# A change to a kernel

A Trainium2 kernel in raw Bass for eight cores. Each change is traced through the code before it is run; then its result is given, and at the end why.

## The inputs

From the reference program:

~~~python
D_MODEL = 2048
BATCH = 1
SEQ = 512
DEPTH = 1
N_MEM = 256
HEAD_DIM = 128
GDN_HEADS = 8
SB_HEADS = 4
MEM_HEADS = 4
GDN_WIDTH = GDN_HEADS * HEAD_DIM
SB_WIDTH = SB_HEADS * HEAD_DIM
MEM_WIDTH = MEM_HEADS * HEAD_DIM
MIX_WIDTH = GDN_WIDTH + SB_WIDTH + MEM_WIDTH
IN_COLS = 4 * GDN_WIDTH + 2 * GDN_HEADS + 3 * SB_WIDTH + MEM_WIDTH
CONV_WIDTH = 4
GDN_CHUNK = 64
SB_BLOCK = 128
PEER_HEADS = 8
PEER_N_KEYS = 128
PEER_N_EXPERTS = PEER_N_KEYS * PEER_N_KEYS
PEER_TOPK = 16
PEER_D_HALF = 128
PEER_D_QUERY = 2 * PEER_D_HALF
PEER_TOKEN_BLOCK = 128
DEEPNORM_ALPHA = (2 * DEPTH) ** 0.25
DEEPNORM_BETA = (8 * DEPTH) ** -0.25
LN_EPS = 1e-5
RMS_EPS = 1e-6
kernel_name = 'hybrid_gdn_stickbreak_mem_peer_deepnorm'
_drawn_inputs = setup_inputs
def setup_inputs(seed: int = 0) -> dict:
    key = jax.random.key(seed)
    ks = jax.random.split(key, 32)
    f32 = jnp.float32
    L = DEPTH
    def nrm(k, shape, scale):
        return jax.random.normal(k, shape, f32) * scale
    def gain(k, shape):
        return 1.0 + 0.02 * jax.random.normal(k, shape, f32)
    def bias(k, shape):
        return 0.02 * jax.random.normal(k, shape, f32)
    dt = jnp.exp(jax.random.uniform(ks[6], (L, GDN_HEADS), f32, math.log(1e-3), math.log(1e-1)))
    return {
        'x': nrm(ks[0], (BATCH, SEQ, D_MODEL), 1.0),
        'mem': nrm(ks[1], (BATCH, N_MEM, D_MODEL), 1.0),
        'ln_emb_w': gain(ks[2], (D_MODEL,)),
        'ln_emb_b': bias(ks[3], (D_MODEL,)),
        'w_in': nrm(ks[4], (L, D_MODEL, IN_COLS), D_MODEL ** -0.5),
        'conv_w': nrm(ks[5], (L, CONV_WIDTH, 3 * GDN_WIDTH), CONV_WIDTH ** -0.5),
        'a_log': jnp.log(jax.random.uniform(ks[7], (L, GDN_HEADS), f32, 1.0, 16.0)),
        'dt_bias': dt + jnp.log(-jnp.expm1(-dt)),
        'gdn_norm_w': gain(ks[8], (L, HEAD_DIM)),
        'sb_norm_w': gain(ks[9], (L, SB_WIDTH)),
        'mem_norm_w': gain(ks[10], (L, MEM_WIDTH)),
        'ln_mem_w': gain(ks[11], (L, D_MODEL)),
        'ln_mem_b': bias(ks[12], (L, D_MODEL)),
        'w_mem_kv': nrm(ks[13], (L, D_MODEL, 2 * MEM_WIDTH), D_MODEL ** -0.5),
        'w_out': nrm(ks[14], (L, MIX_WIDTH, D_MODEL), MIX_WIDTH ** -0.5 * DEEPNORM_BETA),
        'ln1_w': gain(ks[15], (L, D_MODEL)),
        'ln1_b': bias(ks[16], (L, D_MODEL)),
        'peer_wq': nrm(ks[17], (L, D_MODEL, PEER_HEADS * PEER_D_QUERY), D_MODEL ** -0.5),
        'peer_keys1': nrm(ks[18], (L, PEER_N_KEYS, PEER_D_HALF), PEER_D_HALF ** -0.5),
        'peer_keys2': nrm(ks[19], (L, PEER_N_KEYS, PEER_D_HALF), PEER_D_HALF ** -0.5),
        'peer_u': nrm(ks[20], (L, PEER_N_EXPERTS, D_MODEL), D_MODEL ** -0.5),
        'peer_v': nrm(ks[21], (L, PEER_N_EXPERTS, D_MODEL), DEEPNORM_BETA),
        'ln2_w': gain(ks[22], (L, D_MODEL)),
        'ln2_b': bias(ks[23], (L, D_MODEL)),
    }
def setup_inputs(seed=0):
    import zlib
    import numpy as np
    out = dict(_drawn_inputs(seed))
    spreads = {}
    factors = {'gdn_norm_w': 3.017,
     'sb_norm_w': 3.048,
     'mem_norm_w': 2.969,
     'ln2_w': 2.826,
     'ln2_b': 2.879}
    for name, (base, spread) in spreads.items():
        noise = np.random.default_rng([zlib.crc32(name.encode()), seed]).standard_normal(out[name].shape)
        drawn = base * np.exp(spread * noise) if base else spread * noise
        out[name] = __import__('jax').numpy.asarray(drawn.astype(out[name].dtype))
    for name, factor in factors.items():
        out[name] = (out[name] * factor).astype(out[name].dtype)
    return out
~~~

## The kernel

This version passes the check below. Parts that the changes do not touch are left out, as marked.

~~~python
from contextlib import ExitStack, contextmanager
import numpy as np
import concourse.bass as bass
from concourse import mybir
F32 = mybir.dt.float32
F32R = mybir.dt.float32r
U32 = mybir.dt.uint32
ALU = mybir.AluOpType
ACT = mybir.ActivationFunctionType
AX_X = mybir.AxisListType.X
CORES = 8
P = 128
T = 512
OWN = T // CORES
# ... lines 15 to 17 left out
D = 2048
KD = D // P
M = 256
MB = M // P
GH, SH, MH = 8, 4, 4
# ... lines 23 to 31 left out
STEPS = PH * PICKS
UNIT = 2048
COLS = 512
DB = D // COLS
KQ = UNIT // COLS
# ... lines 37 to 47 left out
SV_UNIT, KT_UNIT, SQ_UNIT, MQ_UNIT = (0, 11, 12, 15), (6, 10, 13, 14), (1, 2, 3, 4), (5, 7, 8, 9)
U_Q, U_K, U_V, U_Z = range(4)
UNITS_MEM, UNITS_ATT, UNITS_GDN, UNITS_OUT, UNITS_Q = 2 * MH, 4 * SH, 4 * GH, DB * HEADS // KQ, 2 * PH
EARLY_HEADS = [*range(GH, HEADS), *range(GH - 1)]
EARLY_BLOCKS = DB * len(EARLY_HEADS)
# ... lines 53 to 75 left out
EARLY_X, EDGED = KD - 2, 12
assert len(SLOT) == UNITS
EARLIER = [[b for b in range(c) if SLOT[b] == SLOT[c]] for c in range(UNITS)]
SPLIT_MM, PLAIN_MM = 3 * KD, KD
HI_RING = 4
MIX = [(b, term) for b in range(EARLY_BLOCKS) for term in (range(2) if IS_SPLIT[OUT0 + b // KQ] else (None,))]
# ... lines 82 to 116 left out
class Core:
    def __init__(self, nc, ctx, dram):
# ... lines 119 to 126 left out
        self.ident = sb("ident", [P, P])
# ... lines 128 to 131 left out
        self.both = sb("both", [P, P])
        self.real, self.real_edge = sb("real", [P, TB]), sb("real_edge", [P, CORES - 1, PAD])
        self.o_last = sb("o_last", [P, HALVES, OWN])
        self.h1 = sb("h1", [P, D])
        self.raw, self.mix_lo = over("w_raw", "w_lo_in_place", [P, RAW, UNIT])
        self.bank = ctx.enter_context(nc.psum_tensor("bank", [P, 8, 512], F32))
# ... lines 138 to 161 left out
    def x_bank(self, k):
        return self.bank[:, (k + 1) % 4, :]
    def x_high(self, act, k, s_y, s_hi):
        scale, bias = self.ln_columns[:, W_EMB, k:k + 1], self.ln_columns[:, B_EMB, k:k + 1]
        act.activation(self.turned[:, k % 4, :], self.x_bank(k), ACT.Identity, scale=scale, bias=bias).then_inc(s_y, 1)
        act.activation(self.act_hi[:, k, :], self.x_bank(k), ACT.Identity, scale=scale, bias=bias).then_inc(s_hi, 1)
# ... lines 168 to 196 left out
        before, n = EARLIER[c][-1:], SLOT[c]
# ... lines 198 to 232 left out
    def split_hi(self, act, c):
        self.wait_loaded(act, c)
        self.wait_high(act, c)
        act.activation(self.parts(c)[0], self.slot(c), ACT.Copy).then_inc(self.s_hi, 1)
    def split_lo(self, eng, c):
        hi, lo = self.parts(c)
        eng.wait_ge(self.s_hi, ORDER[c] + 1)
        eng.tensor_tensor(lo, self.slot(c), hi.bitcast(F32), ALU.subtract).then_inc(self.s_lo, PIECES)
# ... lines 241 to 248 left out
    def project_split(self, pe, out, c, hi, lo, part=(0, SPLIT_MM)):
        w_hi, w_lo = self.parts(c)
        for m in range(*part):
# ... lines 252 to 256 left out
            mm = pe.matmul(out, w, x, start=(m == 0), stop=(m == SPLIT_MM - 1))
            if m == SPLIT_MM - 1:
                mm.then_inc(self.s_split_used, 1)
    def project_memory(self, pe, accs, c, hi, lo, part=(0, KQ)):
        w_hi, w_lo = self.parts(c)
        first, last = c < len(accs) // MB, c >= UNITS_MEM - len(accs) // MB
        for i in range(*part):
            k, cols = KQ * (c // 2) + i, slice(i * COLS, (i + 1) * COLS)
            if i == 0:
                self.wait_split(pe, c)
            for n in range(MB):
                tokens = slice(n * P, (n + 1) * P)
                for term, (x, w) in enumerate(((hi, w_hi), (lo, w_hi), (hi, w_lo))):
                    mm = pe.matmul(accs[MB * (c % 2) + n], x[:, k, tokens], w[:, cols], start=(first and i == 0 and term == 0),
                                   stop=(last and i == KQ - 1 and term == 2))
        if part[1] == KQ:
            mm.then_inc(self.s_split_used, 1)
    def project_own(self, pe, out, c, group, own_parts):
        w_parts = self.parts(c)
        self.wait_split(pe, c)
        for i in range(KQ):
            for term, w in enumerate(w_parts):
                mm = pe.matmul(out, own_parts[:, KQ * group + i, :], w[:, i * COLS:(i + 1) * COLS], start=(group == 0 and i == 0 and term == 0),
                               stop=(group == KD // KQ - 1 and i == KQ - 1 and term == 1))
# ... lines 281 to 288 left out
def constants(core, pool, filled, cut):
    for tile in (core.ident, core.both):
# ... lines 291 to 295 left out
    pool.affine_select(out=core.ident[:, :], in_=core.ident[:, :], compare_op=ALU.not_equal, fill=1.0,
# ... lines 297 to 301 left out
    for n, shift in enumerate((-OWN, 0, OWN)):
# ... lines 303 to 306 left out
class LayerNorm:
    def __init__(self, core, ctx, name, slots):
        nc = core.nc
        f = lambda n, shape: ctx.enter_context(nc.sbuf_tensor(name + n, [P, slots] + shape, F32))
        self.core, self.slots = core, slots
        self.stats, self.mean_var = ctx.enter_context(nc.sbuf_tensor(name + "_stats", [P, DB, 6], F32)), f("_mean_var", [2])
# ... lines 313 to 316 left out
    def statistics(self, dve, chain, n, x):
        for q in range(DB):
            chain.mark(dve.bn_stats(self.stats[:, q, :], x[:, q * COLS:(q + 1) * COLS]))
# ... lines 320 to 325 left out
        m = n % self.slots
        pool.wait_ge(self.s_var, n + 1)
        pool.tensor_tensor(self.rstd[0:rows, m, :], self.var[0:rows, m, :], self.core.half_neg[0:rows, 0:1], ALU.pow).then_inc(self.s_rstd, 1)
    def normalize(self, dve, n, x, signal):
        m = n % self.slots
        dve.wait_ge(self.s_rstd, n + 1)
        dve.tensor_scalar(x, x, self.mean_var[:, m, 0:1], self.rstd[:, m, :], ALU.subtract, ALU.mult).then_inc(signal, 1)
    def center(self, dve, out, x, weight, rows=P):
        dve.scalar_tensor_tensor(out=out, in0=x, scalar=self.mean_var[0:rows, 0, 0:1], in1=weight,
                                 op0=ALU.subtract, op1=ALU.mult).then_inc(self.s_scaled, 1)
    def finish(self, dve, n, x, bias, signal, rows=P):
        dve.wait_ge(self.s_scaled, n + 1)
        dve.scalar_tensor_tensor(out=x, in0=x, scalar=self.rstd[0:rows, 0, :], in1=bias,
                                 op0=ALU.mult, op1=ALU.add).then_inc(signal, 1)
def embed(core):
    nc, dram = core.nc, core.dram
    tiles = [("mem", b) for b in range(MB)] + [("x", b) for b in range(TB)]
# ... lines 343 to 348 stand in the diff
        def sem(name):
            return phase_semaphore(nc, ctx, "embed_" + name)
        mem_hi, mem_lo = sb("mem_hi", [P, KD, M], F32R), sb("mem_lo", [P, KD, M], F32R)
        params = core.ln_columns
        rows = [core.act_lo_raw[:, 0, :], core.act_lo_raw[:, 1, :], core.h1[:, :], core.act_lo_raw[:, 3, :], core.act_hi_raw[:, 3, :], core.raw[:, 5, :]]
        ln = LayerNorm(core, ctx, "ln_in", len(tiles))
        s_filled, s_cut = sem("const_filled"), sem("const_cut")
        s_params, s_real, s_chain = sem("params_loaded"), sem("real_loaded"), sem("dve_chain")
        s_row, s_normed = [sem(f"rows_loaded{r}") for r in range(len(rows))], sem("rows_normed")
        s_mem_turned, s_mem_y, s_mem_hi, s_mem_lo = (sem("mem_" + n) for n in ("turned", "weighed", "high", "low"))
        s_turned, s_y, s_x_hi, s_x_lo = (sem("x_" + n) for n in ("turned", "weighed", "high", "low"))
        s_own, s_edges = sem("own_copied"), sem("edges_cleared")
        block = ctx.enter_context(nc.Block())
        def row(n):
            return rows[n]
        def mem_bank(u):
            return core.bank[:, u % BANKS, :].rearrange("p (k n) -> p k n", k=2)
        def x_bank(k):
            return core.x_bank(k)
# ... lines 368 to 400 left out
        def _(pe):
            def turn_mem(u):
                if u >= BANKS:
                    pe.wait_ge(s_mem_hi, 2 * (u - BANKS + 1))
                for i in range(2):
                    for n in range(MB):
                        k = 2 * u + i
                        mm = pe.transpose(mem_bank(u)[:, i, n * P:(n + 1) * P], row(n)[:, k * P:(k + 1) * P], core.ident[:, :])
                mm.then_inc(s_mem_turned, 1)
            def turn(k):
                if k >= BANKS:
                    pe.wait_ge(s_x_hi, k - BANKS + 1)
                for b in range(TB):
                    mm = pe.transpose(x_bank(k)[:, b * P:(b + 1) * P], row(MB + b)[:, k * P:(k + 1) * P], core.ident[:, :])
                mm.then_inc(s_turned, 1)
            def project(c, part=(0, KQ)):
                if part[0] == 0 and c % 2 == 0:
                    pe.wait_ge(s_mem_lo, KQ * (c // 2 + 1))
# ... lines 419 to 423 left out
            project(0)
            for u in range(MEM_PAIRS // 2, MEM_PAIRS):
                turn_mem(u)
            for c in range(1, 5):
                project(c)
            pe.wait_ge(s_mem_hi, KD)
            pe.wait_ge(s_normed, len(tiles))
            for k in range(4):
                turn(k)
            project(5)
            for k in range(4, 8):
                turn(k)
            project(6, (0, KQ - 1))
            for k in range(8, 12):
                turn(k)
            project(6, (KQ - 1, KQ))
            project(7, (0, KQ // 2))
# ... lines 441 to 446 stand in the diff
                act.wait_ge(s_mem_turned, k // 2 + 1)
                if k >= RING:
                    act.wait_ge(s_mem_lo, k - RING + 1)
                src = mem_bank(k // 2)[:, k % 2, :]
                act.activation(mem_y(k), src, ACT.Identity, scale=weight(W_MEM, k), bias=weight(B_MEM, k)).then_inc(s_mem_y, 1)
                act.activation(mem_hi[:, k, :], src, ACT.Identity, scale=weight(W_MEM, k), bias=weight(B_MEM, k)).then_inc(s_mem_hi, 1)
            def x_parts(k):
                act.wait_ge(s_turned, k + 1)
                if k < RING:
                    act.wait_ge(s_mem_lo, KD)
                else:
                    act.wait_ge(s_x_lo, k - RING + 1)
                    act.wait_ge(s_own, k - RING + 1)
                core.x_high(act, k, s_y, s_x_hi)
            act.wait_ge(s_params, 16)
            core.split_hi(act, 0)
            for k in range(4):
                mem_parts(k)
            core.split_hi(act, 1)
            for k in range(4, 12):
                mem_parts(k)
            core.split_hi(act, 2)
            core.split_hi(act, 3)
            for k in range(12, KD):
                mem_parts(k)
            for c in range(4, 7):
                core.split_hi(act, c)
            for k in range(4):
                x_parts(k)
            core.split_hi(act, 7)
            for k in range(4, 12):
                x_parts(k)
            core.split_hi(act, FIRST)
# ... lines 480 to 482 left out
        def _(dve):
# ... lines 484 to 494 left out
            def x_low(some):
                for k in some:
                    dve.wait_ge(s_x_hi, k + 1)
# ... lines 498 to 502 left out
            core.split_lo(dve, 0)
# ... lines 504 to 506 left out
            core.split_lo(dve, 1)
            normalize(2)
            statistics(3)
            core.split_lo(dve, 2)
            normalize(3)
            mem_low(range(8, 12))
            core.split_lo(dve, 3)
# ... lines 514 to 516 left out
            core.split_lo(dve, 4)
# ... lines 518 to 520 left out
            core.split_lo(dve, 5)
            core.split_lo(dve, 6)
            x_low(range(0, 4))
            core.split_lo(dve, 7)
            x_low(range(4, 12))
            core.split_lo(dve, FIRST)
            dve.wait_ge(s_real, 32)
            dve.wait_ge(s_x_lo, EDGED)
            dve.wait_ge(s_own, EDGED)
            core.clear_edges(dve, 0, EDGED, s_edges)
            x_low(range(EDGED, EARLY_X))
def attention(core):
    nc, dram = core.nc, core.dram
    bank = core.bank
    with phase(nc) as ctx:
# ... lines 536 to 539 left out
        PAIRS = SH // 2
# ... lines 541 to 553 left out
        before, not_before = sb("before", [P, OWN]), sb("not_before", [P, OWN])
# ... lines 555 to 559 left out
        s_rows, s_folded = sem("query_rows_copied"), sem("query_rows_turned")
        s_sq, s_mq, s_sv = (sem(f"{n}_copied") for n in ("sq", "mq", "sv"))
        s_spread, s_spread_hi, s_zt = sem("queries_spread"), sem("spread_high"), sem("zt_copied")
        s_z, s_z_sb, s_abs, s_exp, s_ln, s_soft, s_masked = (
            sem(n) for n in ("z_turned", "z_copied", "abs_z", "exp_abs", "ln_one_plus", "softplus", "softplus_masked"))
        s_after, s_arg, s_arg_masked, s_att = (sem(n) for n in ("suffix_sums", "log_weight", "log_weight_masked", "weights"))
        s_scores, s_max, s_exps, s_inv, s_prob = (sem(n) for n in ("mem_scores", "mem_max", "mem_exps", "mem_inverse", "mem_probs"))
        s_svt, s_svt_sb, s_probt, s_probt_sb = (sem(n) for n in ("sv_turned", "svt_copied", "probs_turned", "prob_t_copied"))
        s_own_rows, s_kept = sem("own_turned"), sem("own_kept")
        s_x_y, s_x_hi, s_x_lo, s_x_own, s_edges = (sem("x_" + n) for n in ("weighed", "high", "low", "own_copied", "edges_cleared"))
        s_k_rows, s_k_turned, s_k_copied, s_v_copied = (sem("mem_" + n) for n in ("k_rows_copied", "k_turned", "k_copied", "v_copied"))
        s_o, s_o_sb, s_o_sq, s_ms, s_rstd, s_on, s_turned, s_ot = (
            sem(n) for n in ("o_ready", "o_copied", "square_sums", "mean_squares", "o_rstd", "o_normed", "o_turned", "o_weighed"))
        block = ctx.enter_context(nc.Block())
        def unit(kind, s):
            return ATT0 + kind[s]
        def spread_unit(p):
# ... lines 577 to 583 stand in the diff
        SVT_PS = bank[:, 5, :]
        SCORE_PS = bank[0:OWN, 6, :].rearrange("p (h t) -> p h t", h=2)
        PROBT_PS = bank[:, 6, 0:2 * MB * OWN].rearrange("p (h b n) -> p h b n", h=2, b=MB)
        O_PS = bank[0:OWN, 7, :].rearrange("p (h k n) -> p h k n", h=2, k=2)
        OWN_PS = [bank[0:OWN, b, :] for b in (6, 7, 4, 5)]
        accs = core.memory_accs()
        def k_bank(pair):
            return bank[:, 4 + pair, :].rearrange("p (h t) -> p h t", h=2)
        def flat(tile):
            return tile.rearrange("p b h n -> p (b h n)")
        def piece(tile, r):
            return tile[:, r * PIECE:(r + 1) * PIECE]
        def over_heads(mask):
            return mask.unsqueeze(1).to_broadcast([P, 2, OWN])
        k_rows = core.mk[:, :, :].rearrange("p h t -> p (h t)").rearrange("p (n d) -> p n d", n=MB)
        FIRST_PART, SECOND_PART = 3, 27
        @block.sync
# ... lines 601 to 607 left out
        def _(pe):
# ... lines 609 to 615 left out
            def spread(p, r):
                if r == 0:
                    pe.wait_ge(s_sq, 1)
                    for h in range(2):
                        core.wait_loaded(pe, unit(KT_UNIT, 2 * p + h))
# ... lines 621 to 630 left out
                for i in range(KD // PIECES):
                    k = KD // PIECES * r + i
                    for h in range(2):
                        mm = pe.matmul(out[:, i, h, :], core.slot(unit(KT_UNIT, 2 * p + h))[:, k * P:(k + 1) * P], sq[:, 2 * p + h, :], start=True, stop=True)
# ... lines 635 to 637 left out
            def meet_x(p, part):
                if part[0] == 0 and p:
                    pe.wait_ge(s_sv, 2)
                core.project_split(pe, ZT_PS[p], spread_unit(p), core.act_hi, core.act_lo, part)
            def values(s, part=(0, SPLIT_MM)):
# ... lines 643 to 649 left out
                core.project_split(pe, SV_PS[s], unit(SV_UNIT, s), core.act_hi, core.act_lo, part)
            def turn_z(p):
                pe.wait_ge(s_zt, p + 1)
                for j in range(TB):
                    mm = pe.transpose(Z_PS[:, j, :, :].rearrange("p h n -> p (h n)"), zt[:, j * P:(j + 1) * P], core.ident[:, :])
                mm.then_inc(s_z, 1)
            def suffix_sums(p):
                pe.wait_ge(s_masked, p + 1)
                for j in range(TB):
                    for jj in range(j, TB):
                        mm = pe.matmul(AFTER_PS[:, j, :, :].rearrange("p h n -> p (h n)"), (core.tri_ge if jj == j else core.ones)[:, :],
                                       soft[:, jj, :, :].rearrange("p h n -> p (h n)"), start=(jj == j), stop=(jj == TB - 1))
                mm.then_inc(s_after, 1)
            def scores(p):
                pe.wait_ge(s_mq, 1)
                if p:
                    pe.wait_ge(s_probt_sb, p)
                for h in range(2):
                    mm = pe.matmul(SCORE_PS[:, h, :], mq[:, 2 * p + h, :], core.mk[:, 2 * p + h, :], start=True, stop=True)
                mm.then_inc(s_scores, 1)
            def turn_values(s):
# ... lines 671 to 676 stand in the diff
            def turn_probs(p):
                pe.wait_ge(s_prob, p + 1)
                for h in range(2):
                    for j in range(MB):
                        mm = pe.transpose(PROBT_PS[:, h, j, :], prob[:, h, j * P:(j + 1) * P], core.ident[0:OWN, 0:OWN])
                mm.then_inc(s_probt, 1)
            def outputs(p):
                pe.wait_ge(s_probt_sb, p + 1)
                if p:
                    pe.wait_ge(s_ot, 8 * p)
                pe.wait_ge(s_att, p + 1)
                pe.wait_ge(s_svt_sb, 2 * p + 2)
                for h in range(2):
                    s = 2 * p + h
                    for j in range(MB):
                        pe.matmul(O_PS[:, h, MEM, :], prob_t[:, h, j, :], core.mv[:, j, s * P:(s + 1) * P], start=(j == 0), stop=(j == MB - 1))
                    for j in range(TB):
                        mm = pe.matmul(O_PS[:, h, STICK, :], z[:, j, h, :], svt[:, h, j, :], start=(j == 0), stop=(j == TB - 1))
                mm.then_inc(s_o, 1)
            def gates(some):
                for k in some:
                    for term, x in enumerate((core.act_hi, core.act_lo)):
                        pe.matmul(bank[0:4 * GH, GATES_BANK, :], wg_parts[:, k, :, :].rearrange("p a n -> p (a n)"), x[:, k, :],
                                  start=(k == 0 and term == 0), stop=(k == KD - 1 and term == 1))
            def turn_memory_keys():
                pe.wait_ge(s_k_rows, MB)
                for pair in range(MH // 2):
                    for i in range(2):
                        for n in range(MB):
                            mm = pe.transpose(k_bank(pair)[:, i, n * P:(n + 1) * P], k_rows[:, n, (2 * pair + i) * P:(2 * pair + i + 1) * P], core.ident[:, :])
                mm.then_inc(s_k_turned, 1)
            def turn_own():
                pe.wait_ge(s_v_copied, MB)
                for q in range(DB):
                    if q == 2:
                        pe.wait_ge(s_k_copied, MH // 2)
                    for j in range(4):
                        mm = pe.transpose(OWN_PS[q][:, j * P:(j + 1) * P], core.act_own[:, 4 * q + j, PAD:PAD + OWN], core.ident[:, :])
                    mm.then_inc(s_own_rows, 1)
            def turn_outputs(p):
                pe.wait_ge(s_on, p + 1)
                for h in range(2):
                    for kind in (MEM, STICK):
                        mm = pe.transpose(OT_PS[:, h, kind, :], o[:, h, kind, :], core.ident[0:OWN, 0:OWN])
                mm.then_inc(s_turned, 1)
# ... lines 722 to 741 stand in the diff
            values(1, (0, FIRST_PART))
            turn_z(0)
            values(1, (FIRST_PART, SECOND_PART))
            suffix_sums(0)
            values(1, (SECOND_PART, SPLIT_MM))
            values(2, (0, 8))
            turn_values(1)
            turn_probs(0)
            for r in range(PIECES):
                spread(1, r)
                values(2, (8 + 8 * r, 16 + 8 * r))
            outputs(0)
# ... lines 754 to 761 stand in the diff
            values(3, (FIRST_PART, SECOND_PART))
            suffix_sums(1)
            values(3, (SECOND_PART, SPLIT_MM))
# ... lines 765 to 776 stand in the diff
            def copied(c, dst, src, signal, scale=1.0):
                core.wait_used(act, c)
                act.activation(dst, src, ACT.Copy, scale=scale).then_inc(signal, 1)
            def spread_high(p, r):
                if r == 0:
                    core.wait_high(act, spread_unit(p))
                act.wait_ge(s_spread, PIECES * p + r + 1)
                ins = act.activation(piece(core.parts(spread_unit(p))[0], r), SPREAD_PS[r % 2], ACT.Copy)
                ins.then_inc(s_spread_hi if r < PIECES - 1 else core.s_hi, 1)
            def take_values(s):
                if s:
                    act.wait_ge(s_svt, s)
                copied(unit(SV_UNIT, s), sv[:, :], SV_PS[s], s_sv)
            def take_turned_values(s):
                act.wait_ge(s_svt, s + 1)
                if s >= 2:
                    act.wait_ge(s_o, s // 2)
# ... lines 794 to 814 left out
                for h in range(2):
                    act.activation(prob[:, h, :], SCORE_PS[:, h, :], ACT.Exp, bias=neg_max[:, h:h + 1], accum_out=row_sum[:, h:h + 1]).then_inc(s_exps, 1)
            def weights(p):
                act.wait_ge(s_arg_masked, p + 1)
                act.activation(flat(z[:, :, :, :]), flat(z[:, :, :, :]), ACT.Exp).then_inc(s_att, 1)
            def take_rows(n, kind):
                if n:
                    act.wait_ge(s_folded, n)
                copied(unit(kind, KD // KQ - 1), q_rows[:, :], ROWS_PS[n], s_rows, SCALE)
            def take_queries(n, dst, signal):
                act.wait_ge(s_folded, n + 1)
                act.activation(dst[:, :, :], Q_PS, ACT.Copy).then_inc(signal, 1)
            for k in range(EARLY_X, KD):
                core.x_high(act, k, s_x_y, s_x_hi)
            for g in range(3):
                core.split_hi(act, unit(SQ_UNIT, g))
            for n in range(MB):
# ... lines 832 to 849 stand in the diff
            take_rows(1, MQ_UNIT)
            core.split_hi(act, unit(SV_UNIT, 2))
            take_queries(1, mq, s_mq)
            take_turned_values(0)
            softplus(0)
            weights(0)
            take_values(1)
            take_turned_values(1)
            take_turned_probs(0)
            for r in range(PIECES):
                spread_high(1, r)
            core.split_hi(act, unit(SV_UNIT, 3))
            take_values(2)
            core.split_hi(act, GDN0 + U_K)
            softplus(1)
            take_turned_values(2)
            weights(1)
            core.split_hi(act, GDN0 + U_V)
            take_values(3)
# ... lines 869 to 871 left out
        def _(dve):
# ... lines 873 to 898 left out
            def weigh(p):
                dve.wait_ge(s_turned, p + 1)
                for h in range(2):
                    s = 2 * p + h
                    for kind, head in ((MEM, GH + SH + s), (STICK, GH + s)):
                        hi, lo = core.o_parts[:, head, 0, :], core.o_parts[:, head, 1, :]
                        w = norm_w[:, 2 * s + kind:2 * s + kind + 1]
                        dve.tensor_scalar(hi, OT_PS[:, h, kind, :], w, None, ALU.mult).then_inc(s_ot, 1)
                        dve.wait_ge(s_ot, 8 * p + 4 * h + 2 * kind + 1)
                        dve.scalar_tensor_tensor(out=lo, in0=OT_PS[:, h, kind, :], scalar=w, in1=hi.bitcast(F32), op0=ALU.mult,
                                                 op1=ALU.subtract).then_inc(s_ot, 1)
            for k in range(EARLY_X, KD):
                dve.wait_ge(s_x_hi, k - EARLY_X + 1)
                dve.wait_ge(s_x_y, k - EARLY_X + 1)
                core.x_low(dve, k, s_x_lo, s_x_own)
            dve.wait_ge(s_x_lo, KD - EARLY_X)
            dve.wait_ge(s_x_own, KD - EARLY_X)
# ... lines 916 to 930 stand in the diff
                    spread_low(p, r)
                if p:
                    norm(p - 1)
                    scale_outputs(p - 1)
                dve.wait_ge(s_scores, p + 1)
                dve.tensor_reduce(neg_max[:, :], SCORE_PS, AX_X, ALU.max, negate=True).then_inc(s_max, 1)
                if p:
                    weigh(p - 1)
                dve.wait_ge(s_z_sb, p + 1)
                dve.scalar_tensor_tensor(out=flat(absz[:, :, :, :]), in0=flat(z[:, :, :, :]), scalar=-1.0, in1=flat(z[:, :, :, :]),
                                         op0=ALU.mult, op1=ALU.max).then_inc(s_abs, 1)
                dve.wait_ge(s_ln, p + 1)
                dve.scalar_tensor_tensor(out=flat(soft[:, :, :, :]), in0=flat(Z_PS), scalar=0.0, in1=flat(absz[:, :, :, :]),
                                         op0=ALU.max, op1=ALU.add).then_inc(s_soft, 1)
                dve.wait_ge(s_exps, 2 * (p + 1))
                dve.reciprocal(inv_sum[:, :], row_sum[:, :]).then_inc(s_inv, 1)
                dve.wait_ge(s_inv, p + 1)
# ... lines 948 to 950 left out
            norm(PAIRS - 1)
            scale_outputs(PAIRS - 1)
            weigh(PAIRS - 1)
        @block.gpsimd
        def _(pool):
# ... lines 956 to 958 left out
            pool.tensor_tensor(before[:, :], core.tri_le[:, P - OWN:P], core.ident[:, P - OWN:P], ALU.subtract).then_inc(s_const, 1)
# ... lines 960 to 969 left out
            for i, part in enumerate((core.act_hi, core.act_lo)):
                pool.tensor_copy(own_parts[:, :, i * OWN:(i + 1) * OWN], part[:, :, FIRST_OWN:T].bitcast(F32)).then_inc(s_own_parts, 1)
            core.wait_split(pool, spread_unit(0))
            core.split_lo(pool, unit(SV_UNIT, 1))
            core.split_lo(pool, unit(SV_UNIT, 2))
# ... lines 975 to 978 left out
            core.split_lo(pool, unit(SV_UNIT, 3))
            mask_softplus(1)
            mask_weights(1)
            core.split_lo(pool, GDN0 + U_K)
            core.split_lo(pool, GDN0 + U_V)
            power(1)
def delta_net(core):
    nc, dram = core.nc, core.dram
    bank = core.bank
    Q, K, V, Z = U_Q, U_K, U_V, U_Z
    with phase(nc) as ctx:
# ... lines 990 to 1034 left out
        s_o_mm, s_o, s_o_sq, s_ms, s_rstd, s_on, s_o_turned, s_ot = (
# ... lines 1036 to 1038 left out
        def unit(h, u):
            return GDN0 + 4 * h + u
        def later(h, u):
            return unit(h + 2, u) if h + 2 < GH else MIX_SPLIT[(K, V).index(u)]
# ... lines 1043 to 1062 left out
        QK_PS, O_PS, OT_PS = bank[:, 4, 0:OWN], bank[0:OWN, 4, P:2 * P], bank[:, 4, 2 * P:2 * P + OWN]
# ... lines 1064 to 1083 left out
        def _(pe):
            def turn_keys(h):
# ... lines 1086 to 1088 left out
                for n in range(TB):
                    mm = pe.transpose(chunk(bank[:, 6, :], n), chunk(y_k, n), core.ident[:, :])
# ... lines 1091 to 1094 left out
            def project(h, u, part=None):
# ... lines 1096 to 1099 left out
                if u in (K, V):
                    core.project_split(pe, PROJ_PS[u], unit(h, u), core.act_hi, core.act_lo, part or (0, SPLIT_MM))
                else:
                    x = core.act_own[:, :, :] if u == Q else core.act_own[:, :, PAD:PAD + OWN]
                    core.project_plain(pe, PROJ_PS[u], unit(h, u), x, part or (0, PLAIN_MM))
            def interleaved(wide, narrow):
                order = []
                for m in range(SPLIT_MM):
# ... lines 1108 to 1112 left out
            def mix(n):
                b, term = MIX[n]
                d, i = divmod(b, len(EARLY_HEADS))
                c, place = OUT0 + b // KQ, b % KQ
# ... lines 1117 to 1126 left out
                if EARLY_HEADS[i] == GH - 2 and d == 0:
                    pe.wait_ge(s_ot, GH - 1)
                o = core.o_parts[:, EARLY_HEADS[i], :, :].rearrange("p a n -> p (a n)")
                w = (core.slot(c) if term is None else core.parts(c)[term])[:, place * COLS:(place + 1) * COLS]
                mm = pe.matmul(bank[:, d % 2, :], o.bitcast(F32) if term is None else o, w, start=first, stop=last)
                if place == KQ - 1 and term != 0:
# ... lines 1133 to 1135 left out
            def fold(d):
                pe.wait_ge(s_partial, d + 1)
                pe.matmul(bank[:, OUT_BANK[d], :], core.both[:, :], core.h1[:, d * COLS:(d + 1) * COLS], start=True, stop=False)
# ... lines 1139 to 1148 left out
            def turn_outputs(h):
                pe.wait_ge(s_on, h + 1)
                pe.transpose(OT_PS, o[:, :], core.ident[0:OWN, 0:OWN]).then_inc(s_o_turned, 1)
            def turn(h):
# ... lines 1153 to 1159 left out
                for n in range(TB):
                    mm = pe.transpose(chunk(bank[:, 7, :], n), chunk(y_v, n), core.ident[:, :])
# ... lines 1162 to 1166 left out
                for lv in range(LEVELS):
                    if lv:
# ... lines 1169 to 1176 left out
                        if lv == 1 and h:
                            turn_outputs(h - 1)
# ... lines 1179 to 1216 left out
            project(0, K, (0, SPLIT_MM // 4))
            pe.wait_ge(s_g_copied, 1)
            for b in range(TB):
                for part in range(2):
                    mm = pe.matmul(bank[:, 5, b * 2 * GH:(b + 1) * 2 * GH], ab_t[:, b * P:(b + 1) * P],
                                   core.ident[0:4 * GH, part * 2 * GH:(part + 1) * 2 * GH], start=(part == 0), stop=(part == 1))
            mm.then_inc(s_g_proj, 1)
            project(0, K, (SPLIT_MM // 4, SPLIT_MM))
# ... lines 1225 to 1227 left out
            pe.transpose(bank[0:TB * GH, 2, P:2 * P], gbeta[:, :, :].rearrange("p b h -> p (b h)"), core.ident[:, :]).then_inc(s_g_sums, 1)
# ... lines 1229 to 1238 left out
            for d in range(DB):
                if d == DB // 2:
                    turn_outputs(GH - 1)
                fold(d)
        @block.scalar
        def _(act):
            def take(h, u):
                c = unit(h, u)
# ... lines 1247 to 1277 left out
            def turn(h):
                tanh_z(h)
                if h + 1 == GH:
                    for c in MIX_SPLIT[EARLY_HI:]:
                        core.split_hi(act, c)
# ... lines 1283 to 1286 left out
                core.split_hi(act, later(h, K))
# ... lines 1288 to 1293 left out
                core.split_hi(act, later(h, V))
# ... lines 1295 to 1299 left out
                if h + 2 == GH:
                    for c in MIX_SPLIT[2:EARLY_HI]:
                        core.split_hi(act, c)
# ... lines 1303 to 1328 left out
            core.split_hi(act, unit(1, K))
# ... lines 1330 to 1335 left out
            core.split_hi(act, unit(1, V))
# ... lines 1337 to 1339 left out
        def _(dve):
# ... lines 1341 to 1391 left out
            def apply_gate(h):
                dve.wait_ge(s_o_turned, h + 1)
                if h == GH - 1:
                    dve.scalar_tensor_tensor(out=core.o_last[:, :, :], in0=twice(OT_PS), scalar=norm_w[:, 0:1], in1=twice(y_z[:, :]),
                                             op0=ALU.mult, op1=ALU.mult).then_inc(s_ot, 1)
                else:
                    hi, lo = core.o_parts[:, h, 0, :], core.o_parts[:, h, 1, :]
                    chain.link(dve.scalar_tensor_tensor(out=y_z[:, :], in0=OT_PS, scalar=norm_w[:, 0:1], in1=y_z[:, :],
                                                        op0=ALU.mult, op1=ALU.mult))
                    chain.link(dve.tensor_copy(hi, y_z[:, :]))
                    dve.tensor_tensor(lo, y_z[:, :], hi.bitcast(F32), ALU.subtract).then_inc(s_ot, 1)
            lowered = [0]
            split_units = [unit(h, u) for h in range(1, GH) for u in (K, V)] + MIX_SPLIT
# ... lines 1405 to 1408 left out
            def turn(h):
# ... lines 1410 to 1417 left out
                for lv in range(LEVELS):
                    if lv == 0:
                        dve.wait_ge(s_low, h + 1)
                        chain.link(dve.tensor_tensor(blocks(inv_t[:, :]), blocks(low_t[:, :]), over_blocks(level_mask[:, 0, :]), ALU.mult))
                        dve.tensor_tensor(blocks(inv_t[:, :]), blocks(inv_t[:, :]), over_blocks(core.ident[:, :]), ALU.add).then_inc(s_xt, 1)
# ... lines 1423 to 1460 left out
                    if lv == 1:
# ... lines 1462 to 1464 left out
                        if h:
                            dve.wait_ge(s_ot, h)
# ... lines 1467 to 1508 left out
                if not more:
                    add_partial(DB - 1)
            def add_partial(d):
                if d < DB - 1:
                    dve.wait_ge(s_mixed, d + 1)
                else:
                    dve.wait_ge(core.s_split_used, ORDER[OUT0 + EARLY_BLOCKS // KQ - 1] + 1)
                x = core.h1[:, d * COLS:(d + 1) * COLS]
# ... lines 1517 to 1522 left out
            dve.memset(core.h1[OWN:P, :], 0.0).then_inc(s_zero, 1)
# ... lines 1524 to 1625 left out
def mix_out(core, h1_t, keys, s_keys):
    nc, dram, h1 = core.nc, core.dram, core.h1
    bank = core.bank
    with phase(nc) as ctx:
# ... lines 1630 to 1636 left out
        s_turned, s_kept = sem("h1_turned"), sem("h1_t_copied")
        block = ctx.enter_context(nc.Block())
        QUARTER_KD = KD // DB
        WARM = 12
        last_unit = Q0 - 1
        def cols(tile, d):
            return tile[:, d * COLS:(d + 1) * COLS]
# ... lines 1644 to 1648 left out
        def _(pe):
            core.wait_loaded(pe, last_unit)
            for d in range(DB):
                mm = pe.matmul(bank[:, OUT_BANK[d], :], core.o_last[:, :, :].rearrange("p a n -> p (a n)"),
                               cols(core.slot(last_unit), d), start=False, stop=True)
                mm.then_inc(s_mixed if d < DB - 1 else core.s_plain_used, 1)
            for i in range(WARM):
                pe.matmul(bank[:, 4 + LAST, 0:P], core.ident[:, :], core.ident[:, :], start=True, stop=True)
            for d in range(DB):
                pe.wait_ge(s_normed, d + 1)
                for j in range(QUARTER_KD):
                    k = QUARTER_KD * d + j
                    mm = pe.transpose(bank[:, 4 + d, j * P:(j + 1) * P], h1[:, k * P:(k + 1) * P], core.ident[:, :])
                mm.then_inc(s_turned, 1)
                if d:
                    pe.wait_ge(s_kept, d)
                    project_queries(core, pe, h1_t, 0, range(QUARTER_KD * (d - 1), QUARTER_KD * d))
            pe.wait_ge(s_kept, DB)
            project_queries(core, pe, h1_t, 0, range(KD - QUARTER_KD, KD))
        @block.scalar
        def _(act):
            for d in range(DB):
                act.wait_ge(s_turned, d + 1)
                act.activation(h1_t[:, QUARTER_KD * d:QUARTER_KD * (d + 1), :],
                               bank[:, 4 + d, :].rearrange("p (k n) -> p k n", k=QUARTER_KD), ACT.Copy).then_inc(s_kept, 1)
        @block.vector
        def _(dve):
            chain = Chain(dve, s_chain)
            for d in range(DB):
                if d < DB - 1:
# ... lines 1679 to 1685 left out
            for some in (range(DB // 2), range(DB // 2, DB)):
                for d in some:
                    ln.center(dve, cols(h1, d), bank[:, OUT_BANK[d], :], cols(ln_w, d))
                dve.wait_ge(ln.s_rstd, 1)
                for d in some:
                    ln.finish(dve, d, cols(h1, d), cols(ln_b, d), s_normed)
# ... lines 1692 to 1694 left out
def experts(core, h1_t, keys, s_keys):
    nc, dram, h1 = core.nc, core.dram, core.h1
    bank = core.bank
# ... lines 1698 to 1700 left out
    with phase(nc) as ctx:
# ... lines 1702 to 1713 left out
        expert, gates = sb("expert", [P, STEPS], U32), sb("gates", [P, STEPS])
        dots, weights = sb("dots", [P, STEPS]), sb("weights", [P, STEPS])
        rows, acc = sb("rows", [P, 2, D]), sb("acc", [P, SUMMED * COLS])
# ... lines 1717 to 1731 left out
        def cols(tile, d):
            return tile[:, d * COLS:(d + 1) * COLS]
# ... lines 1734 to 1737 left out
        def _(sp):
# ... lines 1739 to 1741 left out
            for d in range(DB):
                sp.wait_ge(s_normed, d + 1)
                sp.dma_start(dram["out"][:, d * COLS:(d + 1) * COLS], cols(out_rows, d)).then_inc(core.s_out, 16)
            sp.wait_ge(core.s_out, 16 * DB)
        @block.tensor
        def _(pe):
# ... lines 1748 to 1760 left out
            def summed(e):
                pe.wait_ge(s_mix, e + 1)
                pe.wait_ge(s_v[e % V_SLOTS], 16 * (e // V_SLOTS + 1))
                for d in range(SUMMED, DB):
# ... lines 1765 to 1774 left out
            for d in range(SUMMED, DB):
                pe.matmul(bank[0:OWN, 4 + d, :], first_sum[:, :], cols(h1, d), start=True, stop=False)
# ... lines 1777 to 1834 left out
        def _(dve):
# ... lines 1836 to 1853 left out
            def route(h):
# ... lines 1855 to 1877 left out
                for rows, mine in halves:
                    dve.tensor_scalar(gates[rows, here], gate[rows, mine], inv[rows, :], None, ALU.mult).then_inc(s_gates, 1)
            def dot(e):
                dve.wait_ge(s_u[e % U_SLOTS], 16 * (e // U_SLOTS + 1))
                x = U_PLACES[e % U_SLOTS][0]
                dve.scalar_tensor_tensor(out=x, in0=x, scalar=1.0, in1=h1[:, :], op0=ALU.mult, op1=ALU.mult,
                                         accum_out=dots[:, e:e + 1]).then_inc(s_dot, 1)
            def weigh(g):
# ... lines 1886 to 1888 left out
                dve.tensor_tensor(weights[:, here], dots[:, here], gates[:, here], ALU.mult).then_inc(s_weights, 1)
            def accumulate(e):
# ... lines 1891 to 1893 left out
                for some in [slice(0, SUMMED * COLS)] if e < STEPS - 1 else [slice(d * COLS, (d + 1) * COLS) for d in range(SUMMED)]:
# ... lines 1895 to 1909 left out
            dve.tensor_scalar(acc[:, :], h1[:, 0:SUMMED * COLS], first_half[:, :], None, ALU.mult).then_inc(s_acc, 1)
# ... lines 1911 to 1917 left out
            for d in [*range(SUMMED, DB), *range(SUMMED)]:
# ... lines 1919 to 1926 left out
            for d in range(DB):
                ln.center(dve, cols(out_rows, d), bank[0:OWN, 4 + d, :], cols(ln_w, d), OWN)
            dve.wait_ge(ln.s_rstd, 1)
            for d in range(DB):
# ... lines 1931 to 1957 left out
        core = Core(nc, ctx, dram)
# ... lines 1959 to 1969 left out
def kernel(**inputs):
# ... lines 1971 to 1976 left out
    def by_head_block(w):
        w = w.reshape(HEADS, P, DB, COLS)
        early = w[EARLY_HEADS].transpose(2, 0, 1, 3).reshape(EARLY_BLOCKS // KQ, KQ, P, COLS)
# ... lines 1980 to 1986 left out
    def by_chunks(w):
        return w.reshape(KD // KQ, KQ, P, COLS).transpose(0, 2, 1, 3).reshape(KD // KQ, P, UNIT)
# ... lines 1989 to 1991 left out
    for kind, part in ((SQ_UNIT, by_chunks(stick_w)), (SV_UNIT, sv), (KT_UNIT, sk_t), (MQ_UNIT, by_chunks(memory_w))):
        att[list(kind)] = part
    kv = a["w_mem_kv"][0].reshape(KD // KQ, KQ, P, 2, COLS).transpose(0, 3, 2, 1, 4).reshape(UNITS_MEM, P, UNIT)
# ... lines 1995 to 2017 left out
    for core in range(CORES):
# ... lines 2019 to 2026 left out
    dram = {name[3:]: nc.dram_tensor(name, v.shape, F32, kind="ExternalInput").ap() for name, v in maps[0].items()}
    dram["run_rows"] = nc.dram_tensor("run_rows", (TB * GH, 2 * P), F32).ap()
    dram["out"] = nc.dram_tensor("out", (OWN, D), F32, kind="ExternalOutput").ap()
# ... lines 2030 to 2032 left out
~~~

## The check

Each version is built for the chip and then run in the instruction-level simulator with its race detector on. The run must end, and the outputs must be finite and agree with the reference within bounds. A version can fail by a data race, a semaphore race, a deadlock, NaN or inf, wrong values, a read of memory that it has not written, or a refusal by the build. The simulator fills memory that was never written with NaN and refuses most reads of bytes that still belong to an earlier tile. The race detector takes semaphore waits and drains, with what follows from them, as order. Queue order serves between TensorE's matmuls and transposes, except in the row-tile case below; on another engine it does not order a compute instruction's write after an earlier compute instruction's read, whatever the distance. It also counts as data races, when nothing orders them, two engines on one PSUM bank and 32-partition quadrant, reads included; two matmuls from different row tiles of one tiling mode into one bank and quadrant; and two Pool instructions in which different Q7 cores both read or both write the same 16 partitions, the cores being counted from each operand's start partition. A wait on an engine's compute instruction covers its earlier compute instructions. Most reads of SBUF or PSUM bytes last written under another tensor's name are refused, padding included.

## Change 1, to the kernel above

~~~diff
--- before.py
+++ after.py
@@ -343,6 +343,7 @@
     BANKS, RING = 4, 4
     MEM_PAIRS = KD // 2
     FIRST = ATT0 + SV_UNIT[0]
+    WARM = 5
     with phase(nc) as ctx:
         def sb(name, shape, dt=F32):
             return ctx.enter_context(nc.sbuf_tensor(name, shape, dt))
@@ -441,6 +442,9 @@
             for k in range(12, KD):
                 turn(k)
             project(7, (KQ // 2, KQ))
+            pe.wait_ge(s_x_hi, EDGED + 1)
+            for i in range(WARM):
+                pe.matmul(core.x_bank(EDGED)[:, 0:P], core.ident[:, :], core.ident[:, :], start=True, stop=True)
         @block.scalar
         def _(act):
             def mem_parts(k):
@@ -577,7 +581,7 @@
             return unit(KT_UNIT, 2 * p + 1)
         ROWS_PS = [bank[:, 1, :], bank[:, 3, :]]
         Q_PS = bank[:, 0, 0:2 * P].rearrange("p (h n) -> p h n", h=SH)
-        OT_PS = bank[:, 0, 2 * P:4 * P].rearrange("p (h k n) -> p h k n", h=2, k=2)
+        OT_PS = bank[:, 5, 0:2 * P].rearrange("p (h k n) -> p h k n", h=2, k=2)
         SPREAD_PS = [bank[:, 1, :], bank[:, 2, :]]
         Z_PS, AFTER_PS = (bank[:, b, :].rearrange("p (b h n) -> p b h n", b=TB, h=2) for b in (1, 2))
         SV_PS, ZT_PS = [bank[:, b, :] for b in (2, 3, 4, 4)], [bank[:, b, :] for b in (4, 3)]
@@ -671,6 +675,8 @@
                 pe.wait_ge(s_sv, s + 1)
                 if s:
                     pe.wait_ge(s_svt_sb, s)
+                if s >= 2:
+                    pe.wait_ge(s_ot, 8)
                 for j in range(TB):
                     mm = pe.transpose(SVT_PS[:, j * P:(j + 1) * P], sv[:, j * P:(j + 1) * P], core.ident[:, :])
                 mm.then_inc(s_svt, 1)
@@ -722,20 +728,21 @@
             values(0, (0, 3 * EDGED))
             pe.wait_ge(s_edges, 3)
             values(0, (3 * EDGED, SPLIT_MM))
+            turn_memory_keys()
             pe.wait_ge(s_own_parts, 2)
             for g in range(KD // KQ):
                 core.project_own(pe, ROWS_PS[0], unit(SQ_UNIT, g), g, own_parts)
-            turn_memory_keys()
-            turn_own()
+                if g == 1:
+                    turn_own()
             fold_queries(0)
-            pe.wait_ge(s_kept, DB)
-            for g, rounds in enumerate(((0,), (1, 2), (3,), ())):
+            for g, rounds in enumerate(((0,), (1,), (), (2, 3))):
                 core.project_own(pe, ROWS_PS[1], unit(MQ_UNIT, g), g, own_parts)
                 for r in rounds:
                     spread(0, r)
+            pe.wait_ge(s_kept, DB)
+            turn_values(0)
             meet_x(0, (0, SPLIT_MM // 3))
             fold_queries(1)
-            turn_values(0)
             meet_x(0, (SPLIT_MM // 3, 2 * SPLIT_MM // 3))
             scores(0)
             meet_x(0, (2 * SPLIT_MM // 3, SPLIT_MM))
@@ -754,8 +761,9 @@
             values(2, (40, SPLIT_MM))
             meet_x(1, (0, SPLIT_MM // 3))
             scores(1)
+            meet_x(1, (SPLIT_MM // 3, 2 * SPLIT_MM // 3))
             turn_outputs(0)
-            meet_x(1, (SPLIT_MM // 3, SPLIT_MM))
+            meet_x(1, (2 * SPLIT_MM // 3, SPLIT_MM))
             values(3, (0, FIRST_PART))
             turn_z(1)
             turn_values(2)
@@ -765,12 +773,13 @@
             turn_probs(1)
             pe.wait_ge(s_probt_sb, PAIRS)
             pe.wait_ge(s_g_split, 2)
-            gates(range(0, KD // 2))
+            gates(range(0, KD // 4))
             turn_values(SH - 1)
+            gates(range(KD // 4, KD // 2))
+            outputs(PAIRS - 1)
             gates(range(KD // 2, KD))
-            outputs(PAIRS - 1)
+            turn_outputs(PAIRS - 1)
             core.project_plain(pe, bank[:, 0, 0:PAD + OWN], GDN0 + U_Q, core.act_own[:, :, :])
-            turn_outputs(PAIRS - 1)
         @block.scalar
         def _(act):
             act.preload_act_table_set("natural_log_exp_and_others")
@@ -832,18 +841,19 @@
                 act.activation(k_rows[:, n, :], accs[n], ACT.Copy).then_inc(s_k_rows, 1)
             for n in range(MB):
                 act.activation(core.mv[:, n, :], accs[MB + n], ACT.Copy).then_inc(s_v_copied, 1)
-            core.split_hi(act, unit(SQ_UNIT, 3))
-            take_values(0)
             act.wait_ge(s_g_in, 16)
             act.activation(wg_parts[:, :, 0, :], wg[:, :, :], ACT.Copy).then_inc(s_g_split, 1)
-            for g in range(3):
-                core.split_hi(act, unit(MQ_UNIT, g))
-            take_rows(0, SQ_UNIT)
+            core.split_hi(act, unit(SQ_UNIT, 3))
             act.wait_ge(s_k_turned, 1)
             for pair in range(MH // 2):
                 act.activation(core.mk[:, 2 * pair:2 * pair + 2, :], k_bank(pair), ACT.Copy).then_inc(s_k_copied, 1)
+            take_values(0)
+            core.split_hi(act, unit(MQ_UNIT, 0))
+            take_rows(0, SQ_UNIT)
+            core.split_hi(act, unit(MQ_UNIT, 1))
             take_queries(0, sq, s_sq)
-            core.split_hi(act, unit(MQ_UNIT, 3))
+            for g in range(2, 4):
+                core.split_hi(act, unit(MQ_UNIT, g))
             for r in range(PIECES):
                 spread_high(0, r)
             core.split_hi(act, unit(SV_UNIT, 1))
@@ -916,15 +926,14 @@
             core.clear_edges(dve, EDGED, KD, s_edges)
             for g in range(KD // KQ):
                 core.split_lo(dve, unit(SQ_UNIT, g))
+            for g in range(KD // KQ):
+                core.split_lo(dve, unit(MQ_UNIT, g))
+                if g == 0:
+                    for q in range(DB):
+                        dve.wait_ge(s_own_rows, q + 1)
+                        dve.tensor_copy(core.h1[0:OWN, q * COLS:(q + 1) * COLS], OWN_PS[q]).then_inc(s_kept, 1)
             dve.wait_ge(s_g_split, 1)
             dve.tensor_tensor(wg_parts[:, :, 1, :], wg[:, :, :], wg_parts[:, :, 0, :].bitcast(F32), ALU.subtract).then_inc(s_g_split, 1)
-            for g in range(2):
-                core.split_lo(dve, unit(MQ_UNIT, g))
-            for q in range(DB):
-                dve.wait_ge(s_own_rows, q + 1)
-                dve.tensor_copy(core.h1[0:OWN, q * COLS:(q + 1) * COLS], OWN_PS[q]).then_inc(s_kept, 1)
-            for g in range(2, 4):
-                core.split_lo(dve, unit(MQ_UNIT, g))
             dve.wait_ge(s_params, 16)
             for p in range(PAIRS):
                 for r in range(PIECES):
~~~

### Trace

1. The diff by hunk.
 - embed adds `WARM = 5`. At the end of PE it waits `s_x_hi >= EDGED + 1` = 13, then issues five ident×ident matmuls into `x_bank(12)` columns 0:128.
 - `OT_PS` moves from bank 0 columns 256:512 to bank 5 columns 0:256, sharing with `SVT_PS`.
 - `turn_values(s)` gains `wait_ge(s_ot, 8)` for s >= 2.
 - PE start: `turn_memory_keys` moves up, `turn_own` goes after SQ group 1, the spread rounds are redistributed, and the `s_kept` wait and `turn_values(0)` shift.
 - `turn_outputs(0)` moves a third later in `meet_x(1)`.
 - PE tail: gates come in three parts, with `outputs(1)` and `turn_outputs(1)` among them.
 - ACT and DVE starts are reordered to match.

2. Warm matmuls. `x_bank(12)` is bank (12+1)%4 = 1. Is ACT still reading it? `x_high` issues the `turned` activation first and the `act_hi` activation second, and the second raises `s_hi`. The value 13 therefore means both reads for k=12 have finished. k=13 is in bank 2, and k=14 and 15, left for attention, are in banks 3 and 0, so no live data is overwritten. The ACT lines issuing k=12 and 13 are left out, but DVE's `x_low(range(EDGED, EARLY_X))` waits `s_x_hi` 13 and 14 in this phase, so the count arrives. ACT needs nothing from PE after `project(7)`, which precedes the new wait. Operands are fp32 SBUF and the output is 128 fp32 columns in one bank; legal. `ROWS_PS[0]` later opens bank 1 with `start` at group 0, clearing that bank's written bits.

3. Does anything separate the phases? Attention's ACT begins with `core.x_high(act, k, ...)` for k=14, 15 and has no wait on the transposes made by embed's PE. Since that version passes, the phase boundary must order engines; the warm matmuls are behind it too.

4. `turn_memory_keys` now comes right after `values(0)`. It waits `s_k_rows >= 2` and writes banks 4 and 5. Could accumulators for V still be under ACT's read there? `memory_accs` is left out. `turn_own` waits `s_v_copied` before touching banks 6 and 7 and waits `s_k_copied` only before banks 4 and 5. That placement fits K in 4, 5 and V in 6, 7, in which case `s_k_rows` 2 frees exactly banks 4 and 5. `k_rows` aliases `core.mk`; ACT writes `mk` after `wait_ge(s_k_turned, 1)`, so the transposes have read it.

5. `turn_own` after g=1. Banks 6 and 7 follow `s_v_copied` 2; banks 4 and 5 follow `s_k_copied` 2. Can ACT reach the `mk` copies? Before them it runs the wg copy (a DMA wait) and `split_hi(SQ3)`. With eight memory units and SV0 ahead, SQ3 has rank 12 in a ring of four, so it needs SV0 used, and `values(0)` is already issued. No cycle. The open `ROWS_PS[0]` group is in bank 1; the transposes touch other banks, and the Trainium skill's PSUM page limits a clear to the written bank and quadrants.

6. ACT and DVE order. Splits still go SQ3, MQ0, MQ1, MQ2, MQ3, KT1, SV1, matching `ORDER`. MQ0 needs SQ0 used, MQ1 needs SQ1, MQ2 needs SQ2 and MQ3 needs SQ3; PE issues all of those before `fold_queries(0)` except that `turn_own` sits between SQ1 and SQ2. Does `turn_own` need DVE? No, only `s_v_copied` and `s_k_copied`. DVE does MQ0's low part, then the h1 copies on `s_own_rows` 1..4, then MQ1 to MQ3. PE's MQ0 project needs only MQ0's low part, and MQ1's follows the copies, whose transposes are already issued. `wg_parts` low waits `s_g_split` 1, set by ACT early; PE's `s_g_split` 2 wait is much later.

7. Spread rounds. Round 0 follows MQ0, round 1 MQ1, rounds 2 and 3 MQ3. Bank 1 (`ROWS_PS[0]`) was copied by `take_rows(0)`, and bank 2 (`SV_PS[0]`) by `take_values(0)`; both precede `take_queries(0)` on ACT, and `wait_ge(s_sq, 1)` covers them. Round 2 presumably waits for a bank freed by the high and low copies; the lines are left out. By then PE has finished MQ3, so ACT and DVE are past every MQ split and can reach `spread_high(0, 0)` and `spread_low(0, 0)`.

8. KT0 is now released after MQ3. Could MQ3's load need KT0's slot? `SLOT` is left out. Round 0 already waits for KT1, unit 10, to load, before MQ1. Units 7 to 9 come earlier than 10, so if loads are issued in unit order, MQ3's load cannot depend on KT0's release. The sync lines are not printed, which leaves a small residue.

9. The `s_kept` wait moves behind the MQ loop. That loop writes only banks 1, 2 and 3. `turn_values(0)` writes bank 5 after `s_kept` 4, which covers DVE's read of `OWN_PS[3]`; `s_k_copied` was waited earlier. `meet_x(0)` in bank 4 and `scores(0)` in bank 6 come later still.

10. Bank 5 shared by `OT_PS` and `SVT_PS`. `turn_outputs(0)`: ACT's last read was SVT(1), and `outputs(0)` waited `s_svt_sb` 2, so it is closed. Next PE writer is `turn_values(2)`; DVE's `weigh(0)` makes 2×2×2 = 8 increments on `s_ot`, and the new wait asks for 8. `turn_outputs(1)` comes after `outputs(1)`, which waits `s_svt_sb` 4 and `s_ot` 8. ACT's reads of SVT(2) follow `s_svt` 3, hence `weigh(0)`. Every pair is ordered.

11. Does the new `s_ot` wait deadlock? `weigh(0)` lies in DVE's p=1 pass after `norm(0)`, `s_scores` 2 and `s_turned` 1; `outputs(0)`, `scores(1)` and `turn_outputs(0)` all precede `turn_values(2)` on PE. It comes before DVE's `s_z_sb` 2 wait, so it does not depend on the later z work.

12. Tail. `GATES_BANK` is left out. The wait `s_probt_sb >= PAIRS` in front points to bank 6; banks 5 and 7 and the project's bank 0 would have been overwritten by the old order. Under that, `turn_values(3)` and `outputs(1)` in banks 5 and 7 leave the open gates group intact. `outputs(1)` waits on `s_att` 2 and `s_svt_sb` 4, neither fed by gates. `project_plain` in bank 0 no longer meets `OT_PS` there.

13. Weighing. No fault appears in the printed lines. The riskiest new access is PE's `turn_values(2)` rewriting bank 5 under DVE's `OT_PS` reads, closed by `pe.wait_ge(s_ot, 8)`. What remains rests on unprinted slot tables and the order of loads. The forecast is a pass.

Verdict before the run: it passes the check (chance of passing: 86 in 100).

### Result

The version passed the check.

## Why change 1 passed

A near version failed with a data race:

~~~text
PsumBankConflict: PSUM bank conflict (core 0): DVE READ(bank) and the earlier PE WRITE(bank) both use PSUM bank 0, partitions 0-31, and nothing orders them: the earlier instruction is PE instruction #871 and engine DVE is only synchronized with PE instructions through #861.
Prior Instruction I-1490 :  PE Matmult out=[dt.float32@bank_set:[[4096, 128], [1, 67]]] in=[dt.float32@act_own_set+603:[[1072, 128], [1, 67]], dt.float32@w_raw_set+3200:[[12288, 128], [1, 128]]] start_tensor_calc=False stop_tensor_calc=False tile_size=(128, 128) tile_position=(0, 0) 
[cut]
~~~

From that version to this one:

~~~diff
--- before.py
+++ after.py
@@ -582,5 +582,5 @@
         ROWS_PS = [bank[:, 1, :], bank[:, 3, :]]
         Q_PS = bank[:, 0, 0:2 * P].rearrange("p (h n) -> p h n", h=SH)
-        OT_PS = bank[:, 0, 2 * P:4 * P].rearrange("p (h k n) -> p h k n", h=2, k=2)
+        OT_PS = bank[:, 5, 0:2 * P].rearrange("p (h k n) -> p h k n", h=2, k=2)
         SPREAD_PS = [bank[:, 1, :], bank[:, 2, :]]
         Z_PS, AFTER_PS = (bank[:, b, :].rearrange("p (b h n) -> p b h n", b=TB, h=2) for b in (1, 2))
@@ -676,4 +676,6 @@
                 if s:
                     pe.wait_ge(s_svt_sb, s)
+                if s >= 2:
+                    pe.wait_ge(s_ot, 8)
                 for j in range(TB):
                     mm = pe.transpose(SVT_PS[:, j * P:(j + 1) * P], sv[:, j * P:(j + 1) * P], core.ident[:, :])
~~~

The tail is where this could most easily have broken. The kernel before the change ran `core.project_plain(pe, bank[:, 0, 0:PAD + OWN], ...)` ahead of `turn_outputs(PAIRS - 1)`, so DVE's wait on `s_turned` also covered the projection. The change puts the projection last: PE then writes bank 0 while DVE's `weigh(PAIRS - 1)` reads `OT_PS`, released only by the transposes.

`OT_PS = bank[:, 5, 0:2 * P]` keeps those reads off bank 0. The near version still had `bank[:, 0, 2 * P:4 * P]`, and the message names that pair: a PE matmul from `act_own` into bank 0, #871, against a DVE read of bank 0 covered only through #861. Operand offset 603 = 9 × 67 marks the tenth matmul; #861 is thus likely the last transpose. Different columns do not help: the check's rule, which the Trainium skill's PSUM page also gives, goes by bank and quadrant.

The move puts `OT_PS` with `SVT_PS`. `pe.wait_ge(s_ot, 8)` for `s >= 2` holds `turn_values(2)` until the eight increments of `weigh(0)`. `outputs(0)` and `outputs(1)` wait for `s_svt_sb` 2 and 4, so ACT has read bank 5 before each `turn_outputs`. Bank 5 without the `s_ot` wait: not run.

On a chip. No chip run of this version is shown, and a pass in the simulator leaves that open.

The trace in hindsight. The forecast was right. Step 10 decided the sharing of bank 5, and its counts hold: 2×2×2 = 8 on `s_ot`, 2 and 4 on `s_svt_sb`. Step 12's last sentence, "no longer meets `OT_PS` there", is the hazard that the near version met; step 13 ranked `turn_values(2)` above it.

No step's argument is false; only step 1's summary is loose, since `turn_outputs(1)` comes after the third part of the gates, not among the parts. Step 4 rested on the unprinted `memory_accs`, step 7 on unprinted spread waits, step 8 on unprinted `SLOT` and load order, step 12 on a guess at `GATES_BANK`, and step 3 on the earlier pass. For the simulator, the pass settles those doubts as to races and deadlock; it does not reveal the unprinted values.

To carry over. When a PE write moves behind the instruction whose semaphore releases another engine's PSUM read, check that its bank or quadrant differs from the one being read, whatever the columns, or that PE first waits for that read, or that the reading engine's wait also covers the moved write. If the read's tile changes bank, check each later writer of the new bank for a wait on that read.
